# A change to a kernel

A Trainium2 kernel in Tile for eight cores. Each change is traced through the code before it is run; then its result is given, and at the end why.

## The inputs

From the reference program:

~~~python
D_MODEL = 2048
BATCH = 1
SEQ = 256
DEPTH = 1
D_A = D_MODEL // 2
D_B = D_MODEL // 2
D_C = D_MODEL // 2
GROUP = 128
N_GROUPS_B = D_B // GROUP
CHUNK = 128
CONV_A = 3
CONV_C = 31
N_BRANCH = 3
D_FF = -(-8 * D_MODEL // (3 * 256)) * 256
LN_EPS = 1e-5
DEEPNORM_ALPHA = (2 * DEPTH) ** 0.25
DEEPNORM_BETA = (8 * DEPTH) ** -0.25
D_IN = 3 * D_A + 2 * D_B + 2 * D_C + N_BRANCH * D_MODEL
SPLITS = (D_A, 2 * D_A, 3 * D_A, 3 * D_A + D_B, 3 * D_A + 2 * D_B,
          3 * D_A + 2 * D_B + D_C, 3 * D_A + 2 * D_B + 2 * D_C)
kernel_name = "hybrid_gated_conv_sgu_conformer_deepnorm"
_first_inputs = setup_float32
_narrow_inputs = setup_float32
~~~

The reference program's inputs, by name, type and shape, before any split over the cores:

~~~text
x: bfloat16 [1, 256, 2048]
ln_in_g: bfloat16 [2048]
ln_in_b: bfloat16 [2048]
w_in: bfloat16 [1, 2048, 13312]
gate_bias: bfloat16 [1, 6144]
conv_a_w: bfloat16 [1, 3, 1024]
sg_ln_g: bfloat16 [1, 1024]
sg_ln_b: bfloat16 [1, 1024]
sg_w: bfloat16 [1, 8, 128, 128]
sg_b: bfloat16 [1, 8, 128]
cc_conv_w: bfloat16 [1, 31, 1024]
cc_conv_b: bfloat16 [1, 1024]
cc_ln_g: bfloat16 [1, 1024]
cc_ln_b: bfloat16 [1, 1024]
w_branch: bfloat16 [1, 3, 1024, 2048]
w_out: bfloat16 [1, 2048, 2048]
ln_mix_g: bfloat16 [1, 2048]
ln_mix_b: bfloat16 [1, 2048]
w_ffn_in: bfloat16 [1, 2048, 11264]
w_ffn_out: bfloat16 [1, 5632, 2048]
ln_ffn_g: bfloat16 [1, 2048]
ln_ffn_b: bfloat16 [1, 2048]
~~~

## The kernel

This version passes the check below.

~~~python
import concourse.bass as bass
import concourse.tile as tile
from concourse import mybir
from concourse.replica_groups import get_hbm_peer
BF = mybir.dt.bfloat16
F32 = mybir.dt.float32
I32 = mybir.dt.int32
ALU = mybir.AluOpType
ACTF = mybir.ActivationFunctionType
ALPHA = 2.0 ** 0.25
EPS = 1e-5
W8 = ("core_a", "core_b", "hbm")
KB = 16
DEPTH = 3
NT = 23
def input_shard_spec():
    return {
        "x": (None, W8, None),
        "conv_a_w": (None, None, W8),
        "sg_ln_g": (None, W8),
        "sg_ln_b": (None, W8),
        "sg_w": (None, W8, None, None),
        "sg_b": (None, W8, None),
        "cc_conv_w": (None, None, W8),
        "cc_conv_b": (None, W8),
        "cc_ln_g": (None, W8),
        "cc_ln_b": (None, W8),
        "w_branch": (None, None, None, W8),
        "w_out": (None, None, W8),
        "ln_mix_g": (None, W8),
        "ln_mix_b": (None, W8),
        "w_ffn_out": (None, None, W8),
        "ln_ffn_g": (None, W8),
        "ln_ffn_b": (None, W8),
    }
def kernel(tc, ins, outs):
    nc = tc.nc
    out = outs[0]
    from contextlib import ExitStack
    with ExitStack() as es:
        P1 = es.enter_context(tc.sbuf_pool(name="p1", bufs=1))
        PW = es.enter_context(tc.sbuf_pool(name="pw", bufs=1))
        PT = es.enter_context(tc.sbuf_pool(name="pt", bufs=2))
        PS = es.enter_context(tc.psum_pool(name="ps", bufs=6))
        PX = es.enter_context(tc.psum_pool(name="px", bufs=2))
        pid_sp = nc.sync.partition_id()
        pid_dve = nc.vector.partition_id()
        pid_act = nc.scalar.partition_id()
        par_sp = pid_sp % 2
        par_dve = pid_dve % 2
        par_pe = nc.tensor.partition_id() % 2
        xn_all = P1.tile([128, 2, 8, 8, 32], BF, name="xn_all")
        stv_all = P1.tile([128, 8, 12], F32, name="stv_all")
        stc_all = P1.tile([128, 8, 12], F32, name="stc_all")
        yall = [P1.tile([128, 8, 256], BF, name=f"yall{n}") for n in range(3)]
        mall = [[P1.tile([128, 8, 128], BF, name=f"mall{h}{j}") for j in range(2)] for h in range(2)]
        st1_all = [P1.tile([128, 8, 6], F32, name=f"st1_{h}") for h in range(2)]
        x1all = [[P1.tile([128, 8, 128], BF, name=f"x1all{h}{j}") for j in range(2)] for h in range(2)]
        aall = [[P1.tile([128, 8, 2, 128], BF, name=f"aall{h}{c}")[:] for c in range(3 - 2 * h)] for h in range(2)]
        xn_flat = xn_all[:].rearrange("p c r k t -> p (c r k t)")
        for c in range(2):
            aall[1].insert(
                c, xn_flat[:, 2048 * c:2048 * c + 2048].rearrange("p (r i t) -> p r i t", r=8, i=2)
            )
        st2_all = [P1.tile([128, 8, 6 * (h + 1)], F32, name=f"st2_{h}") for h in range(2)]
        oall = yall
        zrecv = {nm: P1.tile([128, 256], BF, name=f"zr_{nm}") for nm in ("cg", "ca", "bv", "ac", "ah", "ab", "bu")}
        shared = [
            *zrecv.values(),
            xn_all, stv_all, stc_all, *yall, *mall[0], *mall[1], *st1_all, *x1all[0], *x1all[1], *aall[0], aall[1][2], *st2_all
        ]
        cc = es.enter_context(
            tc.collective(replica_groups=[list(range(8))], shared_outs=[t[:] for t in shared], sems=36)
        )
        es.enter_context(tc.manual_schedule())
        sem_i = [0]
        def gather(dst, src, join=None):
            if join is None:
                s = cc.sems[sem_i[0]]
                sem_i[0] += 1
                state = [s, 0, []]
            else:
                state = join.state
            state[1] += cc.remote_dma_broadcast_einops(dst, src, remote_sem=state[0], repeat="R p f -> S p R f")
            state[2].append(dst)
            def wait():
                if state[2]:
                    cc.wait_inc(state[0], state[1], acquire=state[2])
                    state[2] = []
            wait.state = state
            return wait
        def to_pair(dst, src):
            s = cc.sems[sem_i[0]]
            sem_i[0] += 1
            for arm in tc.SwitchCoreId([mybir.EngineType.Pool], n=128):
                peer = get_hbm_peer(arm.pa)
                mask = peer.peer_dma_mask
                cc.remote_dma(
                    dst, src, remote_sem=s, pid=peer.peer_pid, routing_id=peer.peer_routing_id, dma_engine_mask=mask
                )
            cc.wait_inc(s, mask.bit_count(), acquire=[dst])
        ones = P1.tile([128, 128], BF, name="ones")
        nc.vector.memset(ones[:], 1.0)
        epst = P1.tile([128, 1], F32, name="epst")
        nc.vector.memset(epst[:], EPS)
        tabs = P1.tile([128, 1], F32, name="tabs")
        def table(func):
            nc.scalar.activation(tabs[:], ones[:, 0:1], func)
        table(ACTF.Sqrt)
        xs = P1.tile([128, 512], BF, name="xs")
        nc.sync.dma_start(out=xs[:], in_=ins["x"][0].rearrange("t (q d) -> q t d", q=4))
        scr = [P1.tile([128, 256], F32, name=f"scr{i}") for i in range(2)]
        gb4 = [t[0:4, :].bitcast(BF) for t in scr]
        for t, nm in zip(gb4, ("ln_in_g", "ln_in_b")):
            nc.scalar.dma_start(out=t, in_=ins[nm].rearrange("(q d) -> q d", q=4))
        rowsB = P1.tile([49, 128], BF, name="rowsB")
        nc.scalar.dma_start(
            out=rowsB[0:6, :],
            in_=ins["gate_bias"][0].rearrange("(n r j p) -> r n j p", n=3, r=8, j=2)[bass.ds(pid_act, 1)].rearrange(
                "r n j p -> (r n) j p"
            ),
        )
        nc.scalar.dma_start(out=rowsB[6:9, :], in_=ins["conv_a_w"][0])
        nc.scalar.dma_start(out=rowsB[9:40, :], in_=ins["cc_conv_w"][0])
        ident = P1.tile([128, 128], BF, name="ident")
        nc.gpsimd.memset(ident[:], 1.0)
        nc.gpsimd.affine_select(
            out=ident[:], in_=ident[:], pattern=[[-1, 128]], compare_op=ALU.is_equal, fill=0.0, base=0,
            channel_multiplier=1,
        )
        sel = P1.tile([4, 128], BF, name="sel")
        nc.gpsimd.memset(sel[:], 1.0)
        for sign, base in ((1, 0), (-1, 31)):
            nc.gpsimd.affine_select(
                out=sel[:], in_=sel[:], pattern=[[sign, 128]], compare_op=ALU.is_ge, fill=0.0, base=base,
                channel_multiplier=-32 * sign,
            )
        o = 40
        for nm in ("cc_conv_b", "cc_ln_g", "cc_ln_b", "sg_ln_g", "sg_ln_b"):
            nc.gpsimd.dma_start(out=rowsB[o:o + 1, :], in_=ins[nm][0:1, :])
            o += 1
        for nm in ("ln_mix_g", "ln_mix_b"):
            nc.gpsimd.dma_start(out=rowsB[o:o + 2, :], in_=ins[nm][0].rearrange("(j p) -> j p", p=128))
            o += 2
        C_GB, C_CA, C_CC = 0, 6, 9
        C_CB, C_CG, C_CBB, C_SG, C_SB, C_MG, C_MB = 40, 41, 42, 43, 44, 45, 47
        warm_src = P1.tile([128, 512], BF, name="warm_src")
        nc.vector.memset(warm_src[:], 0.0)
        ypad = P1.tile([128, 286], BF, name="ypad")
        nc.vector.memset(ypad[:, 0:30], 0.0)
        chpad = P1.tile([128, 258], F32, name="chpad")
        nc.vector.memset(chpad[:, 0:2], 0.0)
        ao = [P1.tile([128, 6, 128], BF, name=f"ao{h}") for h in range(2)]
        flags = P1.tile([128, 3], F32, name="flags")
        nc.vector.memset(flags[:], 1.0)
        nc.vector.memset(flags[:, 1:2], 0.0)
        masks = P1.tile([128, 2], F32, name="masks")
        for i in range(2):
            nc.vector.tensor_copy(masks[:, i:i + 1], flags[:, bass.ds(par_dve + i, 1)])
        even, odd = masks[:, 0:1], masks[:, 1:2]
        tsum = [mall[1][h][:, 0:4, :] for h in range(2)]
        comb = P1.tile([128, 4, 32], F32, name="comb")
        c32 = P1.tile([128, 32], F32, name="c32")
        nc.vector.tensor_reduce(
            out=c32[:], in_=ident[:].rearrange("p (b t) -> p t b", b=4), axis=mybir.AxisListType.X, op=ALU.add
        )
        nc.vector.tensor_scalar(
            comb[:], c32[:].unsqueeze(1).to_broadcast([128, 4, 32]), 0.25, None, op0=ALU.mult
        )
        def warm(n):
            p = PS.tile([128, 512], F32, tag="mm", name="warm")
            for i in range(n):
                nc.tensor.matmul(p[:], warm_src[:, 0:128], warm_src[:], start=i == 0, stop=i == n - 1)
        wq = []
        depth = [DEPTH]
        def order_after(d, a):
            tc.add_manual_dep(
                d.ins, a.ins.name,
                mybir.DependencyInfo(mybir.DependencyClass.Sync, mybir.DependencyReason.DATA), reason="pace",
            )
        def wload(out_, in_, after=None):
            d = nc.sync.dma_start(out=out_, in_=in_)
            deps = [after] if after is not None else []
            if len(wq) >= depth[0]:
                deps.append(wq[-depth[0]])
            for a in deps:
                order_after(d, a)
            wq.append(d)
        win = ins["w_in"][0].rearrange("(k p) e -> p k e", p=128)
        wy = {}
        def load_y(name, sec, parts=((0, 4), (4, 8)), after=None):
            if parts[0][0] == 0:
                wy[name] = PW.tile([128, 8, 256], BF, tag="w4", bufs=7, name=f"wy_{name}")
            t = wy[name]
            for a, b in parts:
                wload(
                    t[:, a:b, :],
                    win[:, bass.ds(par_sp * 8 + a, b - a), bass.ds((pid_sp // 2) * 256 + sec * 1024, 256)],
                    after,
                )
        wg = {}
        def load_g(n):
            t = PW.tile([128, KB, 256], BF, tag="wg", bufs=3, name=f"wg{n}")
            for hf in range(4):
                ks = slice(4 * hf, 4 * hf + 4)
                wload(t[:, ks, :], win[:, ks, bass.ds(pid_sp * 256 + 7168 + n * 2048, 256)])
            wg[n] = t
        load_y("cg", 6)
        load_y("ca", 5)
        load_y("bv", 4, ((0, 4), (4, 6)))
        def newton(var, n, neg=False):
            nq = PT.tile([128, 5, 2], F32, tag="nq", bufs=4, name="nq")
            v, y, a, y1, r = (nq[:, i, 0:n] for i in range(5))
            if neg:
                nc.vector.tensor_scalar(v, var, -1.0, EPS, op0=ALU.mult, op1=ALU.add)
            else:
                nc.vector.tensor_scalar(v, var, EPS, None, op0=ALU.add)
            yield
            nc.vector.tensor_scalar(
                y.bitcast(I32), v.bitcast(I32), -0.5, 1597463007.0, op0=ALU.mult, op1=ALU.add
            )
            yield
            def vyy(y_):
                if n == 1:
                    nc.vector.scalar_tensor_tensor(out=a, in0=v, scalar=y_, in1=y_, op0=ALU.mult, op1=ALU.mult)
                    yield
                else:
                    nc.vector.tensor_tensor(out=a, in0=v, in1=y_, op=ALU.mult)
                    yield
                    nc.vector.tensor_tensor(out=a, in0=a, in1=y_, op=ALU.mult)
                    yield
            yield from vyy(y)
            nc.vector.scalar_tensor_tensor(out=y1, in0=a, scalar=-3.0, in1=y, op0=ALU.add, op1=ALU.mult)
            yield
            yield from vyy(y1)
            nc.vector.tensor_scalar(a, a, 0.0625, -0.75, op0=ALU.mult, op1=ALU.add)
            yield
            nc.vector.tensor_tensor(out=r, in0=a, in1=y1, op=ALU.mult)
            return r
        def rstd_act(var, scale=1.0, n=1):
            t = PT.tile([128, 2, 2], F32, tag="rs", name="rs")
            nc.scalar.activation(t[:, 0, 0:n], var, ACTF.Sqrt, bias=epst[:], scale=scale)
            yield
            nc.vector.reciprocal(out=t[:, 1, 0:n], in_=t[:, 0, 0:n])
            return t[:, 1, 0:n]
        def drain(gen, fill=()):
            fill = list(fill)
            while True:
                try:
                    next(gen)
                except StopIteration as e:
                    for f in fill:
                        f()
                    return e.value
                if fill:
                    fill.pop(0)()
        st = P1.tile([128, 6], F32, name="st")
        nc.vector.bn_stats(out=st[:], in_=xs[:])
        mv = P1.tile([128, 2], F32, name="mv")
        nc.vector.bn_aggr(out=mv[:], in_=st[:])
        nc.vector.scalar_tensor_tensor(
            out=mv[:, 1:2], in0=mv[:, 0:1], scalar=mv[:, 0:1], in1=mv[:, 1:2], op0=ALU.mult, op1=ALU.add
        )
        warm(6)
        grow, brow = (PS.tile([128, 512], F32, tag="mm", name=nm) for nm in ("grow", "brow"))
        nc.tensor.matmul(grow[:], sel[:], gb4[0], start=True, stop=True)
        ps = PX.tile([128, 2], F32, tag="px", name="ps_st")
        nc.tensor.matmul(ps[:], comb[:].rearrange("p b t -> p (b t)"), mv[:], start=True, stop=True)
        nc.tensor.matmul(brow[:], sel[:], gb4[1], start=True, stop=True)
        mv2 = P1.tile([128, 3], F32, name="mv2")
        nc.vector.tensor_copy(mv2[:, 0:2], ps[:])
        nc.vector.scalar_tensor_tensor(
            out=mv2[:, 2:3], in0=mv2[:, 0:1], scalar=mv2[:, 0:1], in1=mv2[:, 1:2], op0=ALU.mult, op1=ALU.subtract
        )
        xg = P1.tile([128, 512], F32, name="xg")
        xh = P1.tile([128, 512], BF, name="xh")
        def xg_half(c):
            cs = slice(256 * c, 256 * c + 256)
            def f():
                nc.vector.scalar_tensor_tensor(
                    out=xg[:, cs], in0=xs[:, cs], scalar=mv2[:, 0:1], in1=grow[:, cs], op0=ALU.subtract, op1=ALU.mult
                )
            return f
        rstd_gen = rstd_act(mv2[:, 2:3], -1.0)
        next(rstd_gen)
        for c in range(2):
            xg_half(c)()
        rstd = drain(rstd_gen)
        xnT = [P1.tile([128, 8, 32], BF, name=f"xnT{c}") for c in range(2)]
        xw = []
        warm(3)
        for c in range(2):
            cs = slice(256 * c, 256 * c + 256)
            nc.vector.scalar_tensor_tensor(
                out=xh[:, cs], in0=xg[:, cs], scalar=rstd, in1=brow[:, cs], op0=ALU.mult, op1=ALU.add
            )
            psx = PX.tile([128, 2, 4, 32], BF, tag="px", name="psx")
            for j in range(2):
                nc.tensor.transpose(
                    psx[:, j].rearrange("p q t -> p (q t)"), xh[:, (2 * c + j) * 128:(2 * c + j + 1) * 128], ident[:]
                )
            dst = xnT[c][:].rearrange("p (q j) t -> p j q t", q=4)
            if c == 0:
                cp = nc.scalar.copy(dst, psx[:])
            else:
                cp = nc.vector.tensor_copy(dst, psx[:])
            xw.append(
                gather(xn_all[:, c].rearrange("p r k t -> p r (k t)"), xnT[c][:].rearrange("p k t -> p (k t)"))
            )
        table(ACTF.Sigmoid)
        sgw = P1.tile([128, 128], BF, name="sgw")
        bs1 = P1.tile([1, 128], BF, name="bs1")
        nc.gpsimd.dma_start(out=sgw[:], in_=ins["sg_w"][0, 0])
        nc.gpsimd.dma_start(out=bs1[:], in_=ins["sg_b"][0, 0:1, :])
        depth[0] = DEPTH + 1
        load_y("bv", 4, ((6, 8),), cp)
        load_y("ac", 1)
        load_y("ah", 2)
        load_y("ab", 0)
        load_y("bu", 3)
        load_g(0)
        load_g(1)
        load_g(2)
        wb = {}
        for n in (2, 0, 1):
            t = PW.tile([128, 8, 256], BF, tag="w4", bufs=7, name=f"wb{n}")
            for hf in range(2):
                ks = slice(4 * hf, 4 * hf + 4)
                wload(t[:, ks], ins["w_branch"][0, n].rearrange("(k p) e -> p k e", p=128)[:, ks])
            wb[n] = t
        depth[0] = DEPTH
        wo = []
        for hf in range(2):
            t = PW.tile([128, 8, 256], BF, tag="w4", bufs=7, name=f"wo{hf}")
            for kk in (0, 4):
                wload(
                    t[:, kk:kk + 4],
                    ins["w_out"][0, hf * 1024 + kk * 128:hf * 1024 + kk * 128 + 512].rearrange("(k p) e -> p k e", p=128),
                )
            wo.append(t)
        wfi = ins["w_ffn_in"][0].rearrange("(k p) e -> p k e", p=128)
        wfx = PW.tile([128, KB, 768], BF, name="wfx")
        wfy = PW.tile([128, KB, 640], BF, name="wfy")
        def load_f(t, o_, u, lo, hi, ks, after=None):
            wload(t[:, ks, o_:o_ + hi - lo], wfi[:, ks, bass.ds(pid_sp * 704 + u * 5632 + lo, hi - lo)], after)
        def load_f_1(after):
            for kk in range(0, KB, 4):
                load_f(wfx, 0, 0, 0, 320, slice(kk, kk + 4), after if kk == 0 else None)
                load_f(wfy, 384, 1, 0, 256, slice(kk, kk + 4))
        def load_f_2(after):
            depth[0] = DEPTH + 1
            for kk in range(0, KB, 2):
                load_f(wfy, 0, 0, 320, 704, slice(kk, kk + 2), after if kk == 0 else None)
                load_f(wfx, 320, 1, 256, 704, slice(kk, kk + 2), after if kk == 0 else None)
            depth[0] = DEPTH
        rows = {key: P1.tile([128, 256], BF, name=f"row_{key}") for key in ("mg", "mb", "fg", "fb")}
        wfo = []
        wfo_src = ins["w_ffn_out"][0].rearrange("(r f) e -> f r e", r=8)
        def load_row(key, nm):
            nc.sync.dma_start(out=rows[key][:], in_=ins[nm][0].partition_broadcast(128))
        def load_fo(after):
            depth[0] = DEPTH + 2
            for c in range(3):
                t = PW.tile([128, 2, 8, 256], BF, tag="wg", bufs=3, name=f"wfo{c}")
                for ii in range(2):
                    i = 2 * c + ii
                    m = 128 if i < 5 else 64
                    lo = 256 if i == 5 else i * 128 + 64 * (i > 1)
                    for r in (0, 4) if i < 5 else ():
                        wload(t[:, ii, r:r + 4], wfo_src[lo:lo + m, r:r + 4], after)
                    for sd in range(2) if i == 5 else ():
                        src = wfo_src.rearrange("f (q s) e -> s f q e", s=2)[sd]
                        wload(t[64 * sd:64 * sd + 64, ii, 0:4], src[lo:lo + 64], after)
                    if i == 0:
                        load_row("mg", "ln_mix_g")
                        load_row("mb", "ln_mix_b")
                wfo.append(t)
            load_row("fg", "ln_ffn_g")
            load_row("fb", "ln_ffn_b")
        warm(3)
        psB_ = PX.tile([128, 50], BF, tag="px", name="psB_")
        nc.tensor.transpose(psB_[:, 0:49], rowsB[:], ident[0:49, 0:49])
        vB = P1.tile([128, 49], F32, name="vB")
        nc.vector.tensor_copy(vB[:], psB_[:, 0:49])
        def col(i):
            return vB[:, i:i + 1]
        diag = P1.tile([128, NT, 128], BF, name="diag")
        def make_diag(k0, k1):
            for k in range(k0, k1):
                nc.vector.tensor_scalar(diag[:, k, :], ident[:], col(C_CC + k), None, op0=ALU.mult)
        make_diag(0, 4)
        warm(4)
        korder = [q * 4 + 2 * c + j for c in range(2) for q in range(4) for j in range(2)]
        def xn(k, hs=slice(0, 8)):
            q, j = divmod(k, 4)
            return xn_all[:, j // 2, hs, 2 * q + j % 2, :]
        kh = [k for c in range(2) for k in range(8) if (k % 4) // 2 == c]
        xnh = [m[:].rearrange("p r (k t) -> p r k t", k=4) for m in mall[0]]
        for c in range(2):
            if c:
                make_diag(4, 10)
            xw[c]()
            nc.vector.tensor_copy(xnh[c], xn_all[:, c, :, bass.ds((pid_dve % 2) * 4, 4), :])
        zown = {}
        pother = {}
        def part(name, sides=(0, 1), chunks=(0, 1)):
            w = wy[name]
            for side in sides:
                if chunks[0] == 0:
                    p = PS.tile([128, 512], F32, tag="mm", name="p_own" if side else "p_other")
                    (zown if side else pother)[name] = p
                p = (zown if side else pother)[name]
                base = par_pe * 128 if side else 128 - par_pe * 128
                for i, k in enumerate(kh):
                    c = (k % 4) // 2
                    if c in chunks:
                        nc.tensor.matmul(
                            p[:, 0:256], w[:, k, bass.ds(base, 128)], xnh[c][:, :, 2 * (k // 4) + k % 2, :],
                            start=i == 0, stop=i == 7 and (side == 0 or name in ("bv", "ac")),
                        )
                if not side and chunks[-1] == 1:
                    snd = PT.tile([128, 256], BF, tag="snd", bufs=3, name="snd")
                    nc.scalar.copy(snd[:], p[:, 0:256])
                    to_pair(zrecv[name][:], snd[:])
        def fin(name):
            p = zown[name]
            nc.tensor.matmul(p[:, 0:256], ident[:], zrecv[name][:], start=False, stop=True)
            return p
        gate = [P1.tile([128, 2, 3, 128], BF, name=f"gate{h}") for h in range(2)]
        def gates(n, h):
            p = PS.tile([128, 512], F32, tag="mm", name="psg")
            for j in range(2):
                for i, k in enumerate(korder):
                    nc.tensor.matmul(
                        p[:, j * 128:(j + 1) * 128], wg[n][:, k, j * 128:(j + 1) * 128], xn(k, slice(4 * h, 4 * h + 4)),
                        start=i == 0, stop=i == KB - 1,
                    )
            for j in range(2):
                nc.scalar.activation(
                    gate[h][:, j, n, :], p[:, j * 128:(j + 1) * 128], ACTF.Sigmoid, bias=col(C_GB + 2 * n + j)
                )
        alph = P1.tile([128, 2, 128], BF, name="alph")
        nc.vector.tensor_scalar(alph[:, 0, :], ident[:], ALPHA, None, op0=ALU.mult)
        nc.vector.scalar_tensor_tensor(
            out=alph[:, 1, :], in0=ident[:], scalar=ALPHA, in1=alph[:, 0, :], op0=ALU.mult, op1=ALU.subtract
        )
        xo = P1.tile([128, 2, 8, 32], BF, name="xo")
        for j in range(2):
            nc.vector.tensor_copy(
                xo[:, j],
                xn_all[:, bass.ds(pid_dve % 2, 1), :, bass.ds((pid_dve // 2) * 2 + j, 1), :].rearrange(
                    "p c r k t -> p (c r k) t"
                ),
            )
        make_diag(10, NT)
        for c in range(2):
            part("cg", chunks=(c,))
            part("ca", chunks=(c,))
        part("bv")
        psw = PX.tile([128, 128], BF, tag="px", name="psw")
        nc.tensor.transpose(psw[:], sgw[:], ident[:])
        wT0 = P1.tile([128, 128], BF, name="wT0")
        nc.vector.tensor_copy(wT0[:], psw[:])
        wT = P1.tile([128, 128], BF, name="wT")
        nc.gpsimd.affine_select(
            out=wT[:], in_=wT0[:], pattern=[[1, 128]], compare_op=ALU.is_ge, fill=0.0, base=0, channel_multiplier=-1
        )
        p_cg = fin("cg")
        sg = xs[:].bitcast(F32)
        nc.scalar.activation(sg, p_cg[:, 0:256], ACTF.Sigmoid)
        table(ACTF.Sqrt)
        p_ca = fin("ca")
        nc.vector.tensor_tensor(out=ypad[:, 30:286], in0=p_ca[:, 0:256], in1=sg, op=ALU.mult)
        vcm = P1.tile([128, 256], BF, name="vcm")
        nc.vector.tensor_tensor(out=vcm[:], in0=zown["bv"][:, 0:256], in1=zrecv["bv"][:], op=ALU.add)
        part("ac")
        cacc = scr[1][:]
        cpart = xnT[0][:].rearrange("p k t -> p (k t)")
        def taps(k0, k1):
            for k in range(k0, k1):
                src, w = ypad[:, k:k + 256], col(C_CC + k)
                if k == NT:
                    nc.vector.tensor_scalar(cacc, src, w, col(C_CB), op0=ALU.mult, op1=ALU.add)
                else:
                    nc.vector.scalar_tensor_tensor(
                        out=cpart if k == 30 else cacc, in0=src, scalar=w, in1=cacc, op0=ALU.mult, op1=ALU.add
                    )
        taps(NT, NT + 4)
        pvt = PX.tile([128, 256], BF, tag="px", name="pvt")
        for h in range(2):
            nc.tensor.transpose(pvt[:, h * 128:(h + 1) * 128], vcm[:, h * 128:(h + 1) * 128], ident[:])
        stv = P1.tile([128, 12], F32, name="stv")
        for h in range(2):
            nc.vector.bn_stats(out=stv[:, 6 * h:6 * h + 6], in_=pvt[:, h * 128:(h + 1) * 128])
        wv = gather(stv_all[:], stv[:])
        vtok = P1.tile([128, 2, 128], BF, name="vtok")
        nc.scalar.copy(vtok[:].rearrange("p h d -> p (h d)"), pvt[:])
        taps(NT + 4, 31)
        part("ah", (0,))
        def stats2(all_):
            m = PT.tile([128, 2, 2], F32, tag="m2t", name="m2t")
            for h in range(2):
                nc.vector.bn_aggr(out=m[:, h, :], in_=all_[:, :, 6 * h:6 * h + 6])
            return m
        stc = P1.tile([128, 12], F32, name="stc")
        ytok = P1.tile([128, 2, 128], BF, name="ytok")
        pcv = [PS.tile([128, 512], F32, tag="mm", name="p_cv") for h in range(2)]
        for h in range(2):
            for k in range(NT):
                nc.tensor.matmul(
                    pcv[h][:, 0:128], ypad[:, k + 128 * h:k + 128 * h + 128], diag[:, k, :], start=k == 0, stop=False
                )
        for h in range(2):
            p = pcv[h]
            nc.tensor.matmul(p[:, 0:128], cpart[:, 128 * h:128 * h + 128], ident[:], start=False, stop=True)
            nc.vector.bn_stats(out=stc[:, 6 * h:6 * h + 6], in_=p[:, 0:128])
            nc.scalar.copy(ytok[:, h], p[:, 0:128])
        wc = gather(stc_all[:], stc[:])
        psr = PX.tile([128, 256], F32, tag="px", name="psr")
        nc.tensor.matmul(psr[:, 0:128], ones[:], wT[:], start=True, stop=True)
        nc.tensor.matmul(psr[:, 128:256], ones[0:1, :], bs1[:], start=True, stop=True)
        R2 = P1.tile([128, 128], F32, name="R2")
        nc.scalar.copy(R2[:], psr[:, 128:256])
        nc.vector.scalar_tensor_tensor(
            out=R2[:], in0=psr[:, 0:128], scalar=col(C_SB), in1=R2[:], op0=ALU.mult, op1=ALU.add
        )
        part("ah", (1,))
        acs = scr[0][:]
        nc.vector.tensor_tensor(out=acs, in0=zown["ac"][:, 0:256], in1=zrecv["ac"][:], op=ALU.add)
        def normed(wait, all_, tok, out_):
            wait()
            m = stats2(all_)
            r = drain(rstd_act(m[:, :, 1], n=2))
            for h in range(2):
                nc.vector.tensor_scalar(
                    out_[:, h], tok[:, h], m[:, h, 0:1], r[:, h:h + 1], op0=ALU.subtract, op1=ALU.mult
                )
        vh = P1.tile([128, 2, 128], BF, name="vh")
        normed(wv, stv_all, vtok, vh)
        part("ab", (0,))
        ch = P1.tile([128, 2, 128], BF, name="ch")
        normed(wc, stc_all, ytok, ch)
        table(ACTF.Sigmoid)
        p_ah = fin("ah")
        nc.vector.tensor_tensor(out=chpad[:, 2:258], in0=p_ah[:, 0:256], in1=acs, op=ALU.mult)
        cva = scr[1][:]
        nc.vector.tensor_scalar(cva, chpad[:, 0:256], col(C_CA), None, op0=ALU.mult)
        for k in (1, 2):
            nc.vector.scalar_tensor_tensor(
                out=cva, in0=chpad[:, k:k + 256], scalar=col(C_CA + k), in1=cva, op0=ALU.mult, op1=ALU.add
            )
        part("ab", (1,))
        part("bu", (0,))
        pc2 = PX.tile([128, 256], BF, tag="px", name="pc2")
        for h in range(2):
            nc.tensor.transpose(pc2[:, h * 128:(h + 1) * 128], ch[:, h], ident[:])
        yown = [P1.tile([128, 256], BF, name=f"yown{n}") for n in range(3)]
        zc = xh[:].bitcast(F32)
        sc = P1.tile([128, 256], F32, name="sc")[:]
        nc.scalar.activation(sc, pc2[:], ACTF.Sigmoid, bias=col(C_CBB), scale=col(C_CG))
        p_ab = fin("ab")
        nc.vector.tensor_scalar(zc, pc2[:], col(C_CG), col(C_CBB), op0=ALU.mult, op1=ALU.add)
        nc.vector.tensor_tensor(out=yown[2][:], in0=zc, in1=sc, op=ALU.mult)
        yw = {2: gather(yall[2][:], yown[2][:])}
        nc.vector.tensor_tensor(out=yown[0][:], in0=p_ab[:, 0:256], in1=cva, op=ALU.mult)
        yw[0] = gather(yall[0][:], yown[0][:])
        pm = PX.tile([128, 256], F32, tag="px", name="pm")
        for h in range(2):
            nc.tensor.matmul(pm[:, h * 128:(h + 1) * 128], vh[:, h], wT[:], start=True, stop=True)
        mixt = sg
        for h in range(2):
            hs = slice(h * 128, (h + 1) * 128)
            nc.vector.scalar_tensor_tensor(
                out=mixt[:, hs], in0=pm[:, hs], scalar=col(C_SG), in1=R2[:], op0=ALU.mult, op1=ALU.add
            )
        part("bu", (1,))
        gates(0, 0)
        p_bu = fin("bu")
        nc.vector.tensor_tensor(out=yown[1][:], in0=p_bu[:, 0:256], in1=mixt, op=ALU.mult)
        yw[1] = gather(yall[1][:], yown[1][:])
        gates(1, 0)
        res = [None]
        pr = PX.tile([128, 256], BF, tag="px", name="pr")
        for j in range(2):
            nc.tensor.transpose(
                pr[:, j * 128:(j + 1) * 128], xo[:, j, 4:8, :].rearrange("p r t -> p (r t)"), ident[:]
            )
        res.append(P1.tile([128, 256], F32, name="res1"))
        nc.scalar.mul(res[1][:], pr[:], ALPHA)
        gates(2, 0)
        mg = [[P1.tile([128, 128], BF, name=f"mg{h}{j}") for j in range(2)] for h in range(2)]
        mw = [[], []]
        pb, pb2, t01 = {}, {}, {}
        def branch(h, j, ns):
            hs = slice(h * 128, (h + 1) * 128)
            for n in ns:
                if n == 2:
                    pb[h, j] = PS.tile([128, 512], F32, tag="mm", name="psb")
                if n == 1 and j == 0:
                    pb2[h] = PS.tile([128, 512], F32, tag="mm", name="psb2")
                p, o_ = (pb2[h], j * 128) if n == 1 else (pb[h, j], n * 64)
                if h == 0 and j == 0:
                    yw[n]()
                for r in range(8):
                    nc.tensor.matmul(
                        p[:, o_:o_ + 128], wb[n][:, r, j * 128:(j + 1) * 128], yall[n][:, r, hs],
                        start=r == 0, stop=r == 7,
                    )
        def branch_a(h, j):
            t = PT.tile([128, 2, 128], F32, tag="ta", bufs=4, name="ta")
            nc.vector.tensor_tensor(
                out=t[:], in0=pb[h, j][:, 0:256].rearrange("p (n t) -> p n t", n=2), in1=gate[h][:, j, 0:3:2], op=ALU.mult
            )
            nc.vector.tensor_tensor(out=t[:, 0, :], in0=t[:, 0, :], in1=t[:, 1, :], op=ALU.add)
            t01[h, j] = t
        def branch_b(h):
            t = PT.tile([128, 2, 128], F32, tag="ta", bufs=4, name="tb")
            for j in range(2):
                js = slice(j * 128, (j + 1) * 128)
                nc.vector.tensor_tensor(out=t[:, j, :], in0=pb2[h][:, js], in1=gate[h][:, j, 1], op=ALU.mult)
            for j in range(2):
                last = nc.vector.tensor_tensor(out=mg[h][j][:], in0=t01[h, j][:, 0, :], in1=t[:, j, :], op=ALU.add)
                mw[h].append(gather(mall[h][j][:], mg[h][j][:]))
            return last
        r2 = [P1.tile([128, 256], F32, name=f"r2_{h}") for h in range(2)]
        def outproj(h):
            p = PS.tile([128, 512], F32, tag="mm", name="pso")
            if h == 0:
                for j in range(2):
                    lhs = xo[:, j, 0:4, :].rearrange("p r t -> p (r t)")
                    for q in range(2):
                        nc.tensor.matmul(
                            p[:, j * 128:(j + 1) * 128], lhs, alph[:, q, :], start=j == 0 and q == 0, stop=False
                        )
            for j in range(2):
                mw[h][j]()
                for r in range(8):
                    k = 2 * r + j
                    nc.tensor.matmul(
                        p[:, 0:256], mall[h][j][:, r, :], wo[k // 8][:, k % 8, :],
                        start=h == 1 and j == 0 and r == 0, stop=j == 1 and r == 7,
                    )
            xp = p[:, 0:256]
            if h:
                xp = PT.tile([128, 256], F32, tag="xp", name="xp")[:]
                nc.vector.tensor_tensor(out=xp, in0=p[:, 0:256], in1=res[h][:], op=ALU.add)
            s1 = PT.tile([128, 6], F32, tag="s1", name="s1")
            nc.vector.bn_stats(out=s1[:], in_=xp)
            return xp, gather(st1_all[h][:], s1[:])
        x1w = [None, None]
        x1o_last = [None]
        def outnorm_a(h, xp, w, act=False):
            w()
            m1 = PT.tile([128, 2], F32, tag="m1", name="m1")
            nc.vector.bn_aggr(out=m1[:], in_=st1_all[h][:])
            q1 = drain(rstd_act(m1[:, 1:2]) if act else newton(m1[:, 1:2], 1))
            xb = PT.tile([128, 256], BF, tag="xb", name="xb")
            for j in range(2):
                js = slice(j * 128, (j + 1) * 128)
                nc.vector.tensor_scalar(xb[:, js], xp[:, js], m1[:, 0:1], q1, op0=ALU.subtract, op1=ALU.mult)
            return xb
        def outnorm_b(h, xb):
            x1o = PT.tile([128, 2, 128], BF, tag="x1o", name="x1o")
            x1w[h] = []
            for j in range(2):
                pt = PX.tile([128, 128], BF, tag="px", name="pt3")
                nc.tensor.transpose(pt[:], xb[:, j * 128:(j + 1) * 128], ident[:])
                if j == 0:
                    nc.scalar.activation(
                        x1o[:, j, :], pt[:], ACTF.Identity, bias=col(C_MB + j), scale=col(C_MG + j)
                    )
                else:
                    x1o_last[0] = nc.vector.tensor_scalar(
                        x1o[:, j, :], pt[:], col(C_MG + j), col(C_MB + j), op0=ALU.mult, op1=ALU.add
                    )
                x1w[h].append(gather(x1all[h][j][:], x1o[:, j, :], x1w[h][0] if h and j else None))
        def resid2(h, xb):
            nc.vector.tensor_tensor(out=r2[h][:], in0=xb[:], in1=rows["mg"][:], op=ALU.mult)
            nc.vector.tensor_tensor(out=r2[h][:], in0=r2[h][:], in1=rows["mb"][:], op=ALU.add)
        aw = [[], []]
        def ffn_tile(h, p, o_, i, u, k, start=None, stop=None):
            if i == 5:
                lhs = wfx[:, k, 256:384]
            elif i < 2:
                lhs = wfy[:, k, 384 + i * 128:512 + i * 128] if u else wfx[:, k, i * 128:i * 128 + 128]
            else:
                lhs = wfx[:, k, 128 + i * 128:256 + i * 128] if u else wfy[:, k, i * 128 - 256:i * 128 - 128]
            nc.tensor.matmul(
                p[:, o_ + u * 128:o_ + (u + 1) * 128], lhs, x1all[h][k % 2][:, k // 2, :],
                start=k == 0 if start is None else start, stop=k == KB - 1 if stop is None else stop,
            )
        def ffn_act(h, p, o_, i):
            sl = PT.tile([128, 128], F32, tag="sl", name="sl")
            if i < 5:
                nc.scalar.activation(sl[:], p[:, o_:o_ + 128], ACTF.Silu)
                nc.vector.tensor_tensor(out=ao[h][:, i, :], in0=p[:, o_ + 128:o_ + 256], in1=sl[:], op=ALU.mult)
            else:
                nc.scalar.activation(sl[64:128, :], p[0:64, o_:o_ + 128], ACTF.Silu)
                for side, mask in ((0, even), (64, odd)):
                    nc.vector.scalar_tensor_tensor(
                        out=ao[h][side:side + 64, 5, :], in0=p[64:128, o_:o_ + 128], scalar=mask[64:128],
                        in1=sl[64:128, :], op0=ALU.mult, op1=ALU.mult,
                    )
            if i % 2 and (h, i // 2) not in ((0, 0), (1, 0)):
                send_act(h, i // 2)
        def send_act(h, c):
            aw[h].append(
                gather(
                    aall[h][c].rearrange("p r i t -> p r (i t)"),
                    ao[h][:, 2 * c:2 * c + 2, :].rearrange("p i t -> p (i t)"),
                    aw[h][0] if c == 1 else None,
                )
            )
        def ffn_in(h, blocks):
            for i in blocks:
                p = PS.tile([128, 512], F32, tag="mm", name="psf")
                nu = 2 if i < 5 else 1
                for j in range(2):
                    if i == 0:
                        x1w[h][j]()
                    for u in range(nu):
                        for r in range(8):
                            ffn_tile(
                                h, p, 0, i, u, 2 * r + j, start=j == u == r == 0, stop=j == 1 and u == nu - 1 and r == 7
                            )
                ffn_act(h, p, 0, i)
        def ffn_in_stream(h, at):
            ps_ = [PS.tile([128, 512], F32, tag="mm", name=f"pss{q}") for q in range(2)]
            where = {2: (ps_[0], 0), 3: (ps_[0], 256), 4: (ps_[1], 0), 5: (ps_[1], 256)}
            for k in range(KB):
                if k in at:
                    at[k]()
                for i in range(2, 6):
                    for u in range(2 if i < 5 else 1):
                        ffn_tile(
                            h, *where[i], i, u, k, start=k == 0 and i in (2, 4) and u == 0,
                            stop=k == KB - 1 and (i, u) in ((3, 1), (5, 0)),
                        )
            for i in range(2, 6):
                ffn_act(h, *where[i], i)
        x2_last = [None]
        def tail_sum(h):
            aw[h][2]()
            tail = aall[h][2][:, :, 1, :].rearrange("p (q s) t -> p q s t", s=2)
            nc.vector.tensor_tensor(out=tsum[h], in0=tail[:, :, 0], in1=tail[:, :, 1], op=ALU.add)
        def ffn_out(h):
            prods = [(aall[h][i // 2][:, r, i % 2, :], wfo[i // 2][:, i % 2, r, :]) for i in range(5) for r in range(8)]
            prods += [(tsum[h][:, q, :], wfo[2][:, 1, q, :]) for q in range(4)]
            x2 = PT.tile([128, 256], F32, tag="xp", name="x2")
            nh = h + 1
            aw[h][1]()
            s2 = PT.tile([128, 2, 6], F32, tag="s2", name="s2")
            for a in range(nh):
                cs = slice(a * 256 // nh, (a + 1) * 256 // nh)
                p = PS.tile([128, 512], F32, tag="mm", name="psy")
                for n_, (lhs, rhs) in enumerate(prods):
                    nc.tensor.matmul(p[:, cs], lhs, rhs[:, cs], start=n_ == 0, stop=n_ == len(prods) - 1)
                x2_last[0] = nc.vector.scalar_tensor_tensor(
                    out=x2[:, cs], in0=r2[h][:, cs], scalar=ALPHA, in1=p[:, cs], op0=ALU.mult, op1=ALU.add
                )
                nc.vector.bn_stats(out=s2[:, a, :], in_=x2[:, cs])
            return x2, gather(st2_all[h][:], s2[:, 0:nh, :].rearrange("p a s -> p (a s)"))
        def final(h, x2, w):
            w()
            m2 = PT.tile([128, 2], F32, tag="m2", name="m2")
            nc.vector.bn_aggr(out=m2[:], in_=st2_all[h][:])
            def scale():
                nc.vector.scalar_tensor_tensor(
                    out=x2[:], in0=x2[:], scalar=m2[:, 0:1], in1=rows["fg"][:], op0=ALU.subtract, op1=ALU.mult
                )
            q2 = drain(rstd_act(m2[:, 1:2]), [scale])
            fo = PT.tile([128, 256], BF, tag="fin", name="fo")
            nc.vector.scalar_tensor_tensor(
                out=fo[:], in0=x2[:], scalar=q2, in1=rows["fb"][:], op0=ALU.mult, op1=ALU.add
            )
            cuts = (0, 128) if h == 0 else (0, 64, 128)
            fw[h] = [
                (a, b, gather(oall[h][a:b], fo[a:b])) for a, b in zip(cuts, cuts[1:])
            ]
        fw = {}
        def store(h):
            for a, b, w in fw[h]:
                w()
                d = (nc.sync if a == 0 else nc.scalar).dma_start(
                    out=out[0, h * 128 + a:h * 128 + b, :], in_=oall[h][a:b].rearrange("p r e -> p (r e)")
                )
                if h == 0:
                    order_after(d, x2_last[0])
        for j in range(2):
            branch(0, j, (2, 0))
            branch_a(0, j)
        branch(1, 0, (2,))
        for j in range(2):
            branch(0, j, (1,))
        load_f_1(branch_b(0))
        gates(0, 1)
        table(ACTF.Sqrt)
        branch(1, 0, (0,))
        st0 = outproj(0)
        xb0 = outnorm_a(0, *st0, act=True)
        table(ACTF.Sigmoid)
        gates(1, 1)
        gates(2, 1)
        outnorm_b(0, xb0)
        table(ACTF.Silu)
        branch_a(1, 0)
        branch(1, 1, (2, 0))
        branch_a(1, 1)
        for j in range(2):
            branch(1, j, (1,))
        load_f_2(branch_b(1))
        ffn_in(0, (0,))
        st1 = outproj(1)
        xb1 = outnorm_a(1, *st1)
        ffn_in(0, (1,))
        load_fo(None)
        def x1_second():
            outnorm_b(1, xb1)
        ffn_in_stream(0, {5: x1_second, 9: lambda: send_act(0, 0), 11: lambda: ffn_in(1, (0, 1))})
        resid2(0, xb0)
        resid2(1, xb1)
        ffn_in(1, (2,))
        send_act(1, 0)
        ffn_in(1, range(3, 6))
        table(ACTF.Sqrt)
        tail_sum(0)
        f0 = ffn_out(0)
        tail_sum(1)
        final(0, *f0)
        f1 = ffn_out(1)
        store(0)
        final(1, *f1)
        store(1)
~~~

## The check

Each version is built for the chip and then run in the instruction-level simulator with its race detector on. The run must end, and the outputs must be finite and agree with the reference within bounds. A version can fail by a data race, a semaphore race, a deadlock, NaN or inf, wrong values, a read of memory that it has not written, or a refusal by the build. The simulator fills memory that was never written with NaN and refuses most reads of bytes that still belong to an earlier tile. Tile gives a tile its slot at its first write; tiles of one tag take their slots in the order in which the code first writes them, while other ready work may be reordered; a deadlock over slots is found when the kernel is built.

## Change 1, to the kernel above

~~~diff
--- before.py
+++ after.py
@@ -190,7 +190,7 @@
         wy = {}
         def load_y(name, sec, parts=((0, 4), (4, 8)), after=None):
             if parts[0][0] == 0:
-                wy[name] = PW.tile([128, 8, 256], BF, tag="w4", bufs=7, name=f"wy_{name}")
+                wy[name] = PW.tile([128, 8, 256], BF, tag="w4", bufs=8, name=f"wy_{name}")
             t = wy[name]
             for a, b in parts:
                 wload(
@@ -205,9 +205,18 @@
                 ks = slice(4 * hf, 4 * hf + 4)
                 wload(t[:, ks, :], win[:, ks, bass.ds(pid_sp * 256 + 7168 + n * 2048, 256)])
             wg[n] = t
+        wb = {}
+        def load_b(n):
+            t = PW.tile([128, 8, 256], BF, tag="w4", bufs=8, name=f"wb{n}")
+            for hf in range(2):
+                ks = slice(4 * hf, 4 * hf + 4)
+                wload(t[:, ks], ins["w_branch"][0, n].rearrange("(k p) e -> p k e", p=128)[:, ks])
+            wb[n] = t
+        depth[0] = 5
+        load_b(2)
         load_y("cg", 6)
         load_y("ca", 5)
-        load_y("bv", 4, ((0, 4), (4, 6)))
+        load_y("bv", 4, ((0, 4),))
         def newton(var, n, neg=False):
             nq = PT.tile([128, 5, 2], F32, tag="nq", bufs=4, name="nq")
             v, y, a, y1, r = (nq[:, i, 0:n] for i in range(5))
@@ -269,7 +278,7 @@
         nc.tensor.matmul(brow[:], sel[:], gb4[1], start=True, stop=True)
         mv2 = P1.tile([128, 3], F32, name="mv2")
         nc.vector.tensor_copy(mv2[:, 0:2], ps[:])
-        nc.vector.scalar_tensor_tensor(
+        var_op = nc.vector.scalar_tensor_tensor(
             out=mv2[:, 2:3], in0=mv2[:, 0:1], scalar=mv2[:, 0:1], in1=mv2[:, 1:2], op0=ALU.mult, op1=ALU.subtract
         )
         xg = P1.tile([128, 512], F32, name="xg")
@@ -277,20 +286,21 @@
         def xg_half(c):
             cs = slice(256 * c, 256 * c + 256)
             def f():
-                nc.vector.scalar_tensor_tensor(
+                return nc.vector.scalar_tensor_tensor(
                     out=xg[:, cs], in0=xs[:, cs], scalar=mv2[:, 0:1], in1=grow[:, cs], op0=ALU.subtract, op1=ALU.mult
                 )
             return f
         rstd_gen = rstd_act(mv2[:, 2:3], -1.0)
         next(rstd_gen)
-        for c in range(2):
-            xg_half(c)()
+        order_after(xg_half(0)(), var_op)
         rstd = drain(rstd_gen)
         xnT = [P1.tile([128, 8, 32], BF, name=f"xnT{c}") for c in range(2)]
         xw = []
         warm(3)
         for c in range(2):
             cs = slice(256 * c, 256 * c + 256)
+            if c:
+                xg_half(1)()
             nc.vector.scalar_tensor_tensor(
                 out=xh[:, cs], in0=xg[:, cs], scalar=rstd, in1=brow[:, cs], op0=ALU.mult, op1=ALU.add
             )
@@ -313,7 +323,7 @@
         nc.gpsimd.dma_start(out=sgw[:], in_=ins["sg_w"][0, 0])
         nc.gpsimd.dma_start(out=bs1[:], in_=ins["sg_b"][0, 0:1, :])
         depth[0] = DEPTH + 1
-        load_y("bv", 4, ((6, 8),), cp)
+        load_y("bv", 4, ((4, 8),), cp)
         load_y("ac", 1)
         load_y("ah", 2)
         load_y("ab", 0)
@@ -321,17 +331,12 @@
         load_g(0)
         load_g(1)
         load_g(2)
-        wb = {}
-        for n in (2, 0, 1):
-            t = PW.tile([128, 8, 256], BF, tag="w4", bufs=7, name=f"wb{n}")
-            for hf in range(2):
-                ks = slice(4 * hf, 4 * hf + 4)
-                wload(t[:, ks], ins["w_branch"][0, n].rearrange("(k p) e -> p k e", p=128)[:, ks])
-            wb[n] = t
+        load_b(0)
+        load_b(1)
         depth[0] = DEPTH
         wo = []
         for hf in range(2):
-            t = PW.tile([128, 8, 256], BF, tag="w4", bufs=7, name=f"wo{hf}")
+            t = PW.tile([128, 8, 256], BF, tag="w4", bufs=8, name=f"wo{hf}")
             for kk in (0, 4):
                 wload(
                     t[:, kk:kk + 4],
@@ -395,12 +400,7 @@
             q, j = divmod(k, 4)
             return xn_all[:, j // 2, hs, 2 * q + j % 2, :]
         kh = [k for c in range(2) for k in range(8) if (k % 4) // 2 == c]
-        xnh = [m[:].rearrange("p r (k t) -> p r k t", k=4) for m in mall[0]]
-        for c in range(2):
-            if c:
-                make_diag(4, 10)
-            xw[c]()
-            nc.vector.tensor_copy(xnh[c], xn_all[:, c, :, bass.ds((pid_dve % 2) * 4, 4), :])
+        make_diag(4, 10)
         zown = {}
         pother = {}
         def part(name, sides=(0, 1), chunks=(0, 1)):
@@ -414,22 +414,29 @@
                 for i, k in enumerate(kh):
                     c = (k % 4) // 2
                     if c in chunks:
+                        if xw[c]:
+                            xw[c]()
+                            xw[c] = None
                         nc.tensor.matmul(
-                            p[:, 0:256], w[:, k, bass.ds(base, 128)], xnh[c][:, :, 2 * (k // 4) + k % 2, :],
-                            start=i == 0, stop=i == 7 and (side == 0 or name in ("bv", "ac")),
+                            p[:, 0:256], w[:, k, bass.ds(base, 128)],
+                            xn_all[:, c, :, bass.ds(par_pe * 4 + 2 * (k // 4) + k % 2, 1), :].rearrange(
+                                "p r k t -> p (r k) t"
+                            ),
+                            start=i == 0, stop=i == 7,
                         )
                 if not side and chunks[-1] == 1:
                     snd = PT.tile([128, 256], BF, tag="snd", bufs=3, name="snd")
                     nc.scalar.copy(snd[:], p[:, 0:256])
                     to_pair(zrecv[name][:], snd[:])
-        def fin(name):
-            p = zown[name]
-            nc.tensor.matmul(p[:, 0:256], ident[:], zrecv[name][:], start=False, stop=True)
-            return p
+        def total(name, dst):
+            nc.vector.tensor_tensor(out=dst, in0=zown[name][:, 0:256], in1=zrecv[name][:], op=ALU.add)
+        sums = [xg[:, 256 * i:256 * i + 256] for i in range(2)]
         gate = [P1.tile([128, 2, 3, 128], BF, name=f"gate{h}") for h in range(2)]
-        def gates(n, h):
+        def gates(n, h, between=None):
             p = PS.tile([128, 512], F32, tag="mm", name="psg")
             for j in range(2):
+                if j and between:
+                    between()
                 for i, k in enumerate(korder):
                     nc.tensor.matmul(
                         p[:, j * 128:(j + 1) * 128], wg[n][:, k, j * 128:(j + 1) * 128], xn(k, slice(4 * h, 4 * h + 4)),
@@ -457,6 +464,10 @@
             part("cg", chunks=(c,))
             part("ca", chunks=(c,))
         part("bv")
+        sg = xs[:].bitcast(F32)
+        total("cg", sg)
+        nc.scalar.activation(sg, sg, ACTF.Sigmoid)
+        table(ACTF.Sqrt)
         psw = PX.tile([128, 128], BF, tag="px", name="psw")
         nc.tensor.transpose(psw[:], sgw[:], ident[:])
         wT0 = P1.tile([128, 128], BF, name="wT0")
@@ -465,14 +476,10 @@
         nc.gpsimd.affine_select(
             out=wT[:], in_=wT0[:], pattern=[[1, 128]], compare_op=ALU.is_ge, fill=0.0, base=0, channel_multiplier=-1
         )
-        p_cg = fin("cg")
-        sg = xs[:].bitcast(F32)
-        nc.scalar.activation(sg, p_cg[:, 0:256], ACTF.Sigmoid)
-        table(ACTF.Sqrt)
-        p_ca = fin("ca")
-        nc.vector.tensor_tensor(out=ypad[:, 30:286], in0=p_ca[:, 0:256], in1=sg, op=ALU.mult)
+        total("ca", sums[0])
+        nc.vector.tensor_tensor(out=ypad[:, 30:286], in0=sums[0], in1=sg, op=ALU.mult)
         vcm = P1.tile([128, 256], BF, name="vcm")
-        nc.vector.tensor_tensor(out=vcm[:], in0=zown["bv"][:, 0:256], in1=zrecv["bv"][:], op=ALU.add)
+        total("bv", vcm[:])
         part("ac")
         cacc = scr[1][:]
         cpart = xnT[0][:].rearrange("p k t -> p (k t)")
@@ -526,7 +533,7 @@
         )
         part("ah", (1,))
         acs = scr[0][:]
-        nc.vector.tensor_tensor(out=acs, in0=zown["ac"][:, 0:256], in1=zrecv["ac"][:], op=ALU.add)
+        total("ac", acs)
         def normed(wait, all_, tok, out_):
             wait()
             m = stats2(all_)
@@ -538,11 +545,11 @@
         vh = P1.tile([128, 2, 128], BF, name="vh")
         normed(wv, stv_all, vtok, vh)
         part("ab", (0,))
+        total("ah", chpad[:, 2:258])
         ch = P1.tile([128, 2, 128], BF, name="ch")
         normed(wc, stc_all, ytok, ch)
         table(ACTF.Sigmoid)
-        p_ah = fin("ah")
-        nc.vector.tensor_tensor(out=chpad[:, 2:258], in0=p_ah[:, 0:256], in1=acs, op=ALU.mult)
+        nc.vector.tensor_tensor(out=chpad[:, 2:258], in0=chpad[:, 2:258], in1=acs, op=ALU.mult)
         cva = scr[1][:]
         nc.vector.tensor_scalar(cva, chpad[:, 0:256], col(C_CA), None, op0=ALU.mult)
         for k in (1, 2):
@@ -558,11 +565,11 @@
         zc = xh[:].bitcast(F32)
         sc = P1.tile([128, 256], F32, name="sc")[:]
         nc.scalar.activation(sc, pc2[:], ACTF.Sigmoid, bias=col(C_CBB), scale=col(C_CG))
-        p_ab = fin("ab")
         nc.vector.tensor_scalar(zc, pc2[:], col(C_CG), col(C_CBB), op0=ALU.mult, op1=ALU.add)
         nc.vector.tensor_tensor(out=yown[2][:], in0=zc, in1=sc, op=ALU.mult)
         yw = {2: gather(yall[2][:], yown[2][:])}
-        nc.vector.tensor_tensor(out=yown[0][:], in0=p_ab[:, 0:256], in1=cva, op=ALU.mult)
+        total("ab", sums[0])
+        nc.vector.tensor_tensor(out=yown[0][:], in0=sums[0], in1=cva, op=ALU.mult)
         yw[0] = gather(yall[0][:], yown[0][:])
         pm = PX.tile([128, 256], F32, tag="px", name="pm")
         for h in range(2):
@@ -575,8 +582,8 @@
             )
         part("bu", (1,))
         gates(0, 0)
-        p_bu = fin("bu")
-        nc.vector.tensor_tensor(out=yown[1][:], in0=p_bu[:, 0:256], in1=mixt, op=ALU.mult)
+        total("bu", sums[1])
+        nc.vector.tensor_tensor(out=yown[1][:], in0=sums[1], in1=mixt, op=ALU.mult)
         yw[1] = gather(yall[1][:], yown[1][:])
         gates(1, 0)
         res = [None]
@@ -665,14 +672,9 @@
             for j in range(2):
                 pt = PX.tile([128, 128], BF, tag="px", name="pt3")
                 nc.tensor.transpose(pt[:], xb[:, j * 128:(j + 1) * 128], ident[:])
-                if j == 0:
-                    nc.scalar.activation(
-                        x1o[:, j, :], pt[:], ACTF.Identity, bias=col(C_MB + j), scale=col(C_MG + j)
-                    )
-                else:
-                    x1o_last[0] = nc.vector.tensor_scalar(
-                        x1o[:, j, :], pt[:], col(C_MG + j), col(C_MB + j), op0=ALU.mult, op1=ALU.add
-                    )
+                x1o_last[0] = nc.vector.tensor_scalar(
+                    x1o[:, j, :], pt[:], col(C_MG + j), col(C_MB + j), op0=ALU.mult, op1=ALU.add
+                )
                 x1w[h].append(gather(x1all[h][j][:], x1o[:, j, :], x1w[h][0] if h and j else None))
         def resid2(h, xb):
             nc.vector.tensor_tensor(out=r2[h][:], in0=xb[:], in1=rows["mg"][:], op=ALU.mult)
@@ -800,8 +802,7 @@
         xb0 = outnorm_a(0, *st0, act=True)
         table(ACTF.Sigmoid)
         gates(1, 1)
-        gates(2, 1)
-        outnorm_b(0, xb0)
+        gates(2, 1, lambda: outnorm_b(0, xb0))
         table(ACTF.Silu)
         branch_a(1, 0)
         branch(1, 1, (2, 0))
~~~

### Trace

1. Hunks in order.
 - `load_y`: tag `w4` goes from 7 to 8 slots.
 - `load_b` is new; `load_b(2)` comes before `cg`; pacing depth becomes 5; `bv` loads are split 0–4 and 4–8.
 - `var_op` is named. `xg_half(0)` is ordered after it, and `xg_half(1)` moves into the c=1 trip.
 - The old `wb` loop becomes `load_b(0)`, `load_b(1)`; `wo` uses 8 slots.
 - The `xnh` block goes, with its two `xw[c]()` calls; only `make_diag(4, 10)` stays.
 - `part` calls `xw[c]()` itself and its matmuls read `xn_all` at a `par_pe` offset.
 - `fin` (identity matmul) becomes `total` (VectorE add); `sums` aliases `xg`; `gates` gets `between`.
 - `sg`, `ypad`, `vcm`, `acs`, `chpad`, `yown[0]` and `yown[1]` are fed by `total`.
 - `outnorm_b` uses VectorE for both halves and runs inside `gates(2, 1)`.

2. Space. A `[128, 8, 256]` bf16 slot costs 4096 bytes per partition, so the new total is added up with 32-byte rounding.
 - Shared tiles: 8192 + 768 + 12288 + 8192 + 384 + 8192 + 16384 + 576 + 3584 = 58560.
 - The remaining P1 tiles, among them `diag` 5888, `ao` 3072, `gate` 3072, `xg`, `rows`, `r2` and `scr` at 2048 each, come to 38432. P1 is 96992.
 - PW: 8·4096 + 3·8192 + 24576 + 20480 = 102400.
 - PT: 256 + 64 + 1536 + 64 + 4096 + 2048 + 64 + 64 + 1024 + 1024 + 1024 + 128 + 64 + 1024 = 12480.
 - The sum is 211872. The Trainium skill's SBUF page gives about 208 KiB usable, that is 212992. The margin is about 1,000 bytes, so it fits, closely.

3. Slots of `w4`. First writes run `wb2, cg, ca, bv, ac, ah, ab, bu`, which is eight, and then `wb0, wb1, wo0, wo1`. Can `wb0` be forced to wait for `wb2`, whose last reader `branch(1, 1, (2, 0))` comes after the first use of `wb0`? A slot comes from the free pool, and `cg` frees one after its matmuls, which need neither `wb0` nor `wb2`. Then `wb1`, `wo0` and `wo1` take the slots of `ca`, `bv` and `ac`. No cycle follows.

4. Pacing. `load_b(2)` gives 2 loads, `cg` 2, `ca` 2, `bv` 1, so the wait at depth 5 is first met by the sixth load, on the first. Every edge points backwards on one queue. The call `load_y("bv", 4, ((4, 8),), cp)` starts at 4, so it reuses `wy["bv"]`, and `cp` is the c=1 copy, which waits on no weight. It closes.

5. LayerNorm part. `xg_half(1)` now writes `xg[:, 256:512]` just before the c=1 `xh` add reads it. `grow` and `xs` are still held. `mv2[:, 2:3]` is written by `var_op` and read by the Sqrt on ScalarE, a tracked dependency. It closes.

6. `total`. The operands are `zown[name][:, 0:256]` in PSUM and `zrecv[name]` in SBUF, so one PSUM tensor input, which the skill's PSUM page allows on VectorE. The matmul group now has `stop=i == 7` for every name, so it is complete. `zrecv` arrives through `to_pair`, whose `cc.wait_inc(..., acquire=[dst])` is in code before every `total`: for example `ah` is sent in `part("ah", (0,))` and added after `part("ab", (0,))`. `sums` overwrites `xg`, last read before the gathers. `chpad[:, 2:258]` read and written in place has equal addresses. No fault.

7. PSUM banks. `cg` and `ca` take four `mm` banks, `bv` two more; the three `p_other` banks are freed by the ScalarE copies, and `ac` needs two. Later `ac` own, `ah` other, two `pcv` and `ah` own make at most five live. `gates(2, 1)` holds one `psg` while `outnorm_b` rotates the two `px` banks. These counts stay within 6 and 2.

8. Waits taken away with `xnh`. In the old code `xw[0]()` and `xw[1]()` stood in the loop of `make_diag(4, 10)`, so everything after it read `xn_all` acquired. Now the only calls are
 `if xw[c]: xw[c](); xw[c] = None` inside `part`.
 Who reads `xn_all` in the code before the first `part`? Between the definition of `gates` and the loop stands, unaltered:
 `nc.vector.tensor_copy(xo[:, j], xn_all[:, bass.ds(pid_dve % 2, 1), :, bass.ds((pid_dve // 2) * 2 + j, 1), :]...)`.
 The first `part("cg", chunks=(0,))` comes after `make_diag(10, NT)`, which itself follows this copy.

9. By hand on core 0: the chunk index is 0, k is 0 then 1, r runs 0 to 7. Core 3 reads chunk 1, k 2 and 3. Those bytes are written only by remote broadcasts of the eight cores, counted on semaphores `cc.sems[0]` and `cc.sems[1]`. At the xo copy neither count has been waited for by any instruction before it: `gather` sends and returns `wait`, and `cc.wait_inc(state[0], state[1], acquire=state[2])` runs only when `wait()` is called.

10. Could something else order the copy? On VectorE it follows the `psx` c=1 copy, `vB`, ten `diag` writes and `alph`; all are local. The local transposes order this core's own send data, not the landing of seven other cores' writes. The skill's DMA page says data has landed only when the full semaphore count has arrived. `xw[1]()` comes even later, in `part("cg", chunks=(1,))`, so odd cores read chunk 1 with two waits still to come. Nothing closes this.

11. What is met? The VectorE read and the remote DMA writes touch the same bytes with no order between them on any schedule. If the read runs first, it also meets bytes never written, NaN in the simulator. If the writes land first, the two accesses are still unordered.

12. The matmuls in `part`: for c=0, `xw[0]()` precedes the first matmul; for c=1, `xw[1]()` precedes it; `korder` reads in `gates` come later. The moving AP `p (r k) t` has partition first and 8×32 columns, at most 256. These are sound.

13. Weighing. The space margin is thin but holds, and slots, banks and `total` hold. The one fault is `xo` reading `xn_all` ahead of both waits. The unordered pair is present on every schedule, so a data race is the leading forecast; an unwritten read, or NaN, is the alternative if the read comes before the data and is reported first.

Verdict before the run: it fails with a data race (chance of passing: 4 in 100).

### Result

The version failed with a data race.

~~~text
concourse.bass_interp.WorkerRaceCondition: Worker process crashed during simulation: 2 (exit code 1), 3 (exit code 1), 7 (exit code 1), 8 (exit code 1)
Worker 2 raised bass_rust.RaceCondition: Multi-core race on xn_all_117: prior op issued by core 1, current op issued by core 1 (detected on core 1)
READ(xn_all_117) without proper synchronization with prior op WRITE(xn_all_117) that updates collective_1_88 to 2, but this READ only waited on collective_1_88 >= 0.
Prior Instruction I-255 :  PL RemoteDMABroadcastHostgenTriggerAnt wait:S[DVE_88]>=22 out=[dt.bfloat16@xn_all_117_set+2048:[[4096, 128], [1, 2048]]] in=[dt.bfloat16@xnT1_238_set:[[256, 128], [1, 256]]] contiguous_bytes=512 remote_sem=102 remote_sem_name=collective_1_88 local_sem_update=SyncUpdate(sync_type='semaphore', id=159, ant_name='DMAHOSTGEN2_88', update_mode='sem-add-imm', update_value=16, update_reg=None) src_stride_d=0 src_stride_i=262144 src_stride_j=0 dst_stride_s=512 dst_stride_i=262144 dst_stride_j=0 dim_i=128 dim_j=1 dst_shared=False cce=0 cce_dtype=0 replica_group_size=8 port_pee [cut]
Current Instruction I-337 : DVE TensorCopy wait:S[DMAHOSTGEN0_88]>=16 out=[dt.bfloat16@xo_336_set:[[512, 128], [1, 256]]] in=[dt.bfloat16@xn_all_117_set:R[DVE_tmp_3996][[4096, 128], [256, 8], [1, 32]]]  layer=timed_kernel
Prior Instruction Traceback:
File "kernel.py", line 318, in kernel
gather(xn_all[:, c].rearrange("p r k t -> p r (k t)"), xnT[c][:].rearrange("p k t -> p (k t)"))
File "kernel.py", line 84, in gather
state[1] += cc.remote_dma_broadcast_einops(dst, src, remote_sem=state[0], repeat="R p f -> S p R f")
~~~

## Trying a fix

Steps 8 to 11 found this. The READ, `I-337`, is the `xo` copy; the prior WRITE is the c=1 `gather` on `collective_1_88`, waited on only at 0. Both `xw` waits must be declared before that copy.

~~~diff
--- before.py
+++ after.py
@@ -453,4 +453,6 @@
         )
         xo = P1.tile([128, 2, 8, 32], BF, name="xo")
+        for w in xw:
+            w()
         for j in range(2):
             nc.vector.tensor_copy(
~~~

Both counts are declared before the first read of `xn_all`, so the `xo` copy and the matmuls of `part` wait for the broadcasts. The calls left in `part` find `state[2]` empty and do nothing. No space, slot or semaphore is added. The remaining risk is a fault that the race hid: the direct matmul reads of `xn_all`, or its later reuse through `aall[1]`, which still comes after the gates have been consumed. Chance of passing: 85 in 100.

The patched version passed the check.

The run confirms that both waits declared ahead of the `xo` loop are enough for the check; the patched version was not run on a chip. The patch cures the fault. It gives up declaring the waits lazily inside `part`: the calls left there now do nothing, and `make_diag(10, NT)` stays behind a copy that waits for the broadcasts. The `xo` loop could instead be moved below the whole loop that calls `part` for `cg` and `ca`, because `xw[1]` is declared only in its second trip and odd cores read chunk 1.

## Why change 1 failed

The deciding rule is a settled tool fact: `cc.wait_inc` by default executes nothing and makes this core's later accesses of the `acquire=` buffers wait for the count, so a read that stands earlier in code gets no wait. In the passing kernel the `xnh` loop, whose `xw[c]()` calls stood ahead of `xo`, gave the copy that order.

On a chip (not run) this is harm too: VectorE can copy `xn_all` before the eight cores' pushes land, and `xo` feeds `pr` and `outproj(0)`. The Trainium skill's DMA page says data has landed only at the full count.

The trace in hindsight. The forecast was right, and steps 8 to 10 decided it. Two wordings of the trace go too far. Step 9's "written only" holds up to the copy: `aall[1][0]` and `aall[1][1]` are views of `xn_all`, and `send_act` later broadcasts into those bytes on other semaphores. Step 6's "last read before the gathers" holds for each half of `xg` against its own gather, since the c=1 half is read after the c=0 gather in code; both reads come before any `total`. Recounted: P1 58560 + 38432 = 96992, PW 102400, PT 12480, total 211872, margin about 1,000 bytes; core 3 reads chunk 1, k 2 and 3; ten diagonal writes precede the copy; the sixth load is the first paced. The result settles which report came first on core 1: the race on chunk 1, read by an odd core, rather than an unwritten read or NaN. The patched version keeps the space, slots, bank use and `total` sums and passes, which settles those doubts for the check. Step 3 leaned on free-pool slot reuse, which the pass supports.

To carry over. When a change moves or makes lazy the call that declares a wait on a remotely written buffer, list every reader and every local writer of that buffer in code order, including unaltered ones outside the edited block. Check that each one that needs the remote data, or touches bytes that the remote writes touch, stands after the declaration or is ordered in another way.
